# A change to a kernel

A Trainium2 kernel in raw Bass. Each change is traced through the code before it is run; then its result is given, and at the end why.

## The inputs

From the reference program:

~~~python
D_MODEL = 1024
BATCH = 1
SEQ = 256
DEPTH = 2
HEAD_DIM = 64
LRU_WIDTH = D_MODEL // 2
LRU_BLOCKS = LRU_WIDTH // HEAD_DIM
SB_HEADS = D_MODEL // 256
FOX_HEADS = D_MODEL // 256
SB_WIDTH = SB_HEADS * HEAD_DIM
FOX_WIDTH = FOX_HEADS * HEAD_DIM
D_MIX = LRU_WIDTH + SB_WIDTH + FOX_WIDTH
CONV_WIDTH = 4
LRU_C = 8.0
D_FF = 2816
Q_BLOCK = 128
N_SUB = 3
EPS = 1e-6
SPLIT_SIZES = (LRU_WIDTH, LRU_WIDTH,
               SB_WIDTH, SB_WIDTH, SB_WIDTH,
               FOX_WIDTH, FOX_WIDTH, FOX_WIDTH,
               FOX_HEADS)
N_IN = sum(SPLIT_SIZES)
SPLIT_POINTS = tuple(int(v) for v in np.cumsum(SPLIT_SIZES)[:-1])
CHUNK = 64
NEG_INF = -1e30
N_MIXERS = 4
GROUP_W = D_MODEL // N_MIXERS
D_MIX_2 = N_MIXERS * GROUP_W
POOL_WINDOWS = (2, 4, 8, 16)
N_POOL_GROUPS = len(POOL_WINDOWS)
POOL_GROUP = GROUP_W // N_POOL_GROUPS
CA_HEADS = GROUP_W // HEAD_DIM
CA_LEFT_CHUNKS = 8
CA_MAX_REL = 256
CA_REL_SIZE = CHUNK + CA_MAX_REL
SA_HEADS = GROUP_W // HEAD_DIM
def setup_inputs(seed=0):
    out = dict(first_inputs(seed))
    for name, value in second_inputs(seed + 1).items():
        if name != "x":
            out[name + "_2"] = value
    return out
def setup_inputs(seed=0):
    import zlib
    import numpy as np
    out = dict(_drawn_inputs(seed))
    spreads = {}
    factors = {'b_rgate': 8.0,
     'b_igate': 8.0,
     'g_mix_2': 3.311,
     'pool_scale_2': 4.66,
     'ca_rel_2': 2.877,
     'mla_g_cq_2': 8.0,
     'mla_g_ckv_2': 7.61,
     'g_group_2': 4.321,
     'g_ffn_2': 4.576}
    for name, (base, spread) in spreads.items():
        noise = np.random.default_rng([zlib.crc32(name.encode()), seed]).standard_normal(out[name].shape)
        drawn = base * np.exp(spread * noise) if base else spread * noise
        out[name] = jnp.asarray(drawn.astype(out[name].dtype))
    for name, factor in factors.items():
        out[name] = (out[name] * factor).astype(out[name].dtype)
    return out
~~~

## The kernel

This version passes the check below. Parts that the changes do not touch are left out, as marked.

~~~python
from contextlib import ExitStack
import numpy as np
import concourse.bass as bass
from concourse import mybir
F32 = mybir.dt.float32
F32R = mybir.dt.float32r
ALU = mybir.AluOpType
ACT = mybir.ActivationFunctionType
AX = mybir.AxisListType
D = 1024
S = 256
KD = 8
NF = 22
# ... lines 14 to 22 stand in the diff
LNEXP = "natural_log_exp_and_others"
def columns(spec):
    at, out = 0, {}
    for name, n in spec:
        out[name] = at
        at += n
    return out, at
# ... lines 30 to 41 left out
SUBS = [("ffn", 0, 0), ("mix1", 0, 1), ("ffn", 0, 2), ("ffn", 1, 0), ("mix1", 1, 1), ("ffn", 1, 2),
        ("mix2", 0, 0), ("ffn", 0, 1), ("mix2", 1, 0), ("ffn", 1, 1)]
NSUB = len(SUBS)
NTICK = {"ffn": 33, "mix1": 14, "mix2": 14}
FIRST_ADA = 8
ADA_N = (21, 3, 19, 19, 2, 18, 3, 20, 3, 4)
NADA = 120
FFN_AT = {n: j for j, n in enumerate(n for n in range(NSUB) if SUBS[n][0] == "ffn")}
ATT0 = {1: 0, 4: 2, 6: 4, 8: 10}
TR0 = {1: 0, 4: 3, 6: 6, 8: 15}
MIX_AT = {1: 0, 4: 1, 6: 2, 8: 3}
PROJ0 = {1: 0, 4: 10, 6: 20, 8: 30}
# ... lines 54 to 69 stand in the diff
        def sb(name, shape, dtype=F32):
            return ctx.enter_context(nc.sbuf_tensor(name, shape, dtype))
# ... lines 72 to 78 stand in the diff
        pad = sb("pad", [128, 16])
        WH = sb("WH", [128, NSPLIT, HALF], F32R)
        WL = sb("WL", [128, NSPLIT, HALF], F32R)
        WFH = sb("WFH", [128, 2, 32], F32R)
        WFL = sb("WFL", [128, 2, 32], F32R)
        SQ = sb("SQ", [128, KD, S])
        cn_at = nc.sbuf_base
        CN = sb("CN", [128, NCONST])
        identr, causalr, sbposr = (nc.alloc_sbuf_tensor_at(k + "r", [128, 128], F32R, offset=cn_at + 4 * CONST[k])
                                   for k in ("ident", "causal", "sbpos"))
        VC = sb("VC", [128, NVEC])
        MOD = sb("MOD", [128, 240])
        AB = sb("AB", [128, 96])
        SM_ = sb("SMALL", [128, 188])
        R = sb("R", [128, S])
        CB = sb("CB", [128, D])
        SCR_N = 22248
        scr_at = nc.sbuf_base
        SCR = sb("SCR", [128, SCR_N])
# ... lines 98 to 104 stand in the diff
        s_hi, s_lo, s_half = sem("s_hi"), sem("s_lo"), sem("s_half")
        s_cload, s_cb, s_mod, s_shift, s_modh = (sem("s_" + k) for k in ("cload", "cb", "mod", "shift", "modh"))
        s_astep, s_dstep = sem("s_astep"), sem("s_dstep")
        s_xr, s_xg, s_xgl, s_fss, s_frs, s_fa, s_fd = (sem("s_" + k) for k in ("xr", "xg", "xgl", "fss", "frs", "fa", "fd"))
        s_xt, s_x0, s_sq, s_ss, s_r = sem("s_xt"), sem("s_x0"), sem("s_sq"), sem("s_ss"), sem("s_r")
        s_xn, s_hh, s_hl = sem("s_xn"), sem("s_hh"), sem("s_hl")
        s_ab, s_yh, s_yl, s_psum, s_free, s_early = (sem("s_" + k) for k in ("ab", "yh", "yl", "psum", "free", "early"))
        s_pstep, s_lamr = sem("s_pstep"), sem("s_lamr")
        s_silu, s_glu, s_ah, s_al = sem("s_silu"), sem("s_glu"), sem("s_ah"), sem("s_al")
        s_op, s_x = sem("s_op"), sem("s_x")
        s_lam, s_lame, s_wfa, s_exact = sem("s_lam"), sem("s_lame"), sem("s_wfa"), sem("s_exact")
        s_prep, s_wfh, s_zero1, s_zero2 = sem("s_prep"), sem("s_wfh"), sem("s_zero1"), sem("s_zero2")
        s_proj = sem("s_proj")
        s_asc, s_amx, s_aex = sem("s_asc"), sem("s_amx"), sem("s_aex")
        s_atr, s_apt, s_apv = sem("s_atr"), sem("s_apt"), sem("s_apv")
        s_gnsq, s_gnss, s_gnr = sem("s_gnsq"), sem("s_gnss"), sem("s_gnr")
        s_gny, s_gnh, s_gnl = sem("s_gny"), sem("s_gnh"), sem("s_gnl")
        s_u, s_gate, s_gelusq, s_gelup, s_sig, s_lrut, s_lrue = (sem("s_" + k) for k in (
            "u", "gate", "gelusq", "gelup", "sig", "lrut", "lrue"))
        s_om, s_mult, s_ylru = sem("s_om"), sem("s_mult"), sem("s_ylru")
        s_wf, s_fabs, s_fln, s_F = sem("s_wf"), sem("s_fabs"), sem("s_fln"), sem("s_F")
        s_fxsq, s_fxss, s_fxr, s_fox = sem("s_fxsq"), sem("s_fxss"), sem("s_fxr"), sem("s_fox")
        s_z, s_zl, s_zs, s_cum, s_ze, s_spv, s_fsel = (sem("s_" + k) for k in ("z", "zl", "zs", "cum", "ze", "spv", "fsel"))
        s_tk, s_relu, s_wsum, s_sel = sem("s_tk"), sem("s_relu"), sem("s_wsum"), sem("s_sel")
        s_savt, s_sav, s_krp, s_gcq, s_msq, s_mss, s_mr, s_rq, s_mn, s_rope, s_qkr = (sem("s_" + k) for k in (
            "savt", "sav", "krp", "gcq", "msq", "mss", "mr", "rq", "mn", "rope", "qkr"))
        s_mq, s_mk, s_mv, s_mkv, s_mlamask, s_zcak = (sem("s_" + k) for k in ("mq", "mk", "mv", "mkv", "mlamask", "zcak"))
        s_pmix, s_poolmm = sem("s_pmix"), sem("s_poolmm")
        s_o, s_oss, s_od, s_ot, s_oh, s_ol = (sem("s_" + k) for k in ("o", "oss", "od", "ot", "oh", "ol"))
        s_op2, s_xp = sem("s_op2"), sem("s_xp")
# ... lines 135 to 149 left out
        units, UNIT0 = [], []
        for n, (kind, l, j) in enumerate(SUBS):
            UNIT0.append(len(units))
            if kind == "mix1":
                units += [(A[f"win{l}"][i], HALF) for i in range(8)] + [(A[f"winv{l}"][i], HALF) for i in range(2)]
                units += [(A[f"wout{l}"][i], HALF) for i in range(4)]
            elif kind == "mix2":
                units += [(A[f"win2_{l}"][i], HALF) for i in range(4)] + [(A[f"win2kv_{l}"], HALF // 2)]
                units += [(A[f"win2_{l}"][i], HALF) for i in (4, 5, 6)] + [(A[f"win2v_{l}"], HALF), (A[f"win2_{l}"][7], HALF)]
                units += [(A[f"wout2_{l}"][i], HALF) for i in range(4)]
            else:
# ... lines 161 to 182 stand in the diff
        class Scratch:
            at = 0
        def scr(n):
            a = Scratch.at
            Scratch.at += n
            assert Scratch.at <= SCR_N, Scratch.at
            return SCR[:, a:a + n]
        x_rows, xr_rows = (SCR[:, a:a + 2048].rearrange("p (t d) -> p t d", t=2) for a in (0, 2048))
        G6 = SCR[:, 2 * NF * S:2 * NF * S + 1536].rearrange("p (i s) -> p i s", i=6)
# ... lines 192 to 203 left out
        Scratch.at = max(Scratch.at, 2 * NF * S + 1536)
# ... lines 205 to 213 left out
        Scratch.at = SCR_N - 512
        JK = scr(256)
        DG = [scr(128) for _ in range(2)]
        Scratch.at = 0
# ... lines 218 to 242 left out
        Scratch.at = max(Scratch.at, 2 * NF * S + 1536)
# ... lines 244 to 247 left out
        TCA, TSA = [[v3(scr(1024), 4), v3(scr(512), 4)] for _ in range(2)]
        SW2 = scr(1792)
        PSR = scr(256)
        assert Scratch.at <= SCR_N - 512
        CAK = SQ[:, 0:4, :]
        OT = [SQ[:, 4 + i, :] for i in range(4)]
        XG = v3(SCR[:, 13000:15048], KD)
        OUT = SCR[:, 15200:17248].rearrange("p (t d) -> p t d", t=2)
# ... lines 256 to 261 stand in the diff
            n = 128 * (t + 1)
            return P2_SM[a % 2][:, 0:4 * n].rearrange("p (h k) -> p h k", h=4)
        def score_bank(n, b, t):
            w = 128 * (t + 1)
            return PS[:, b:b + t + 1, :].rearrange("p a s -> p (a s)").rearrange("p (h k) -> p h k", h=4)
        def depth_of(n):
            return NF if SUBS[n][0] == "ffn" else KD
        def down_half(n):
            return 2 * UNIT0[n + 1] - KD * depth_of(n) // 8
        def down_bank(n, c):
            return (4, 5, 0, 1, 2, 3, 4, 5)[c] if n + 1 < NSUB else (4, 5, 0, 1, 3, 4, 5, 3)[c]
# ... lines 273 to 284 left out
        def summed2(n, r, c):
            k, k0 = (len(ROUNDS[SUBS[n][0]][i]) for i in (r, 0))
            last = (k0 * KD if r else 0) + k * c + k - 1
            if last % 8 == 7:
                return s_half, down_half(n) + last // 8 + 1
            return s_op2, 8 * MIX_AT[n] + 4 * r + c // 2 + 1
        def out_banks(n, r):
            return ((0, 1, 4, 5) if SUBS[n][0] == "mix1" else (0, 1), (2, 3, 0, 1))[r]
        def out_bank2(n, r, c):
            banks = out_banks(n, r)
            return PS[:, banks[c % len(banks)], 0:256]
# ... lines 296 to 301 left out
        def gains_of(n):
            return f"gmix{SUBS[n][1]}" if SUBS[n][0] == "mix1" else f"ggroup{SUBS[n][1]}"
        block = ctx.enter_context(nc.Block())
        @block.sync
        def _(e):
            e.dma_start(VC[:, :], A["vecs"]).then_inc(s_vec, 16)
            e.dma_start(CN[:, FIRST:], A["consts"][:, FIRST:]).then_inc(s_const, 16)
            crow = A["crow"]
            def spread_c(v):
# ... lines 311 to 347 stand in the diff
                    e.wait_ge(done, g + 1)
                    e.dma_start(A["out"][128 * t:128 * t + 128, 512 * g:512 * g + 512],
                                OUT[:, t, 512 * g:512 * g + 512]).then_inc(s_out, 16)
            e.wait_ge(s_out, 64)
        @block.gpsimd
        def _(e):
# ... lines 354 to 362 left out
            for rows in (FQ[64:68, :, :], FK[96:100, :, :]):
                e.dma_start(rows.rearrange("p a s -> p (a s)"), A["onehead"]).then_inc(s_fsel, 16)
            def square_sums(m):
                for c in range(1, KD - 1):
# ... lines 367 to 369 left out
                    e.tensor_tensor(SQ[:, c, :], SQ[:, c - 1, :], SQ[:, c, :], ALU.add).then_inc(s_psum, 1)
            def softplus():
# ... lines 372 to 384 left out
                for m in (11, 9, 7, 5, 3, 1):
                    step(e.tensor_tensor(p_, p_, q_, ALU.mult))
                    step(ts(p_, p_, 1.0 / m, None, ALU.add))
                step(e.tensor_tensor(p_, p_, s_, ALU.mult))
                step(ts(p_, p_, 2.0, None, ALU.mult))
                step(e.tensor_tensor(p_, p_, z, ALU.add))
                for l in range(2):
                    ts(spl[:, 8 * l:8 * l + 4], p_[:, 4 * l:4 * l + 4], 8.0, None, ALU.mult)
                    ts(spl[:, 8 * l + 4:8 * l + 8], p_[:, 4 * l:4 * l + 4], -8.0, None, ALU.mult)
                    last = ts(SM_[:, 156 + l:157 + l], vec(f"gqk{l}"), 0.125, None, ALU.mult)
                last.then_inc(s_prep, 1)
# ... lines 396 to 405 stand in the diff
                    e.dma_start(SW2[:, 0:1536], A[f"mla{l}"]).then_inc(s_mlaw, 16)
                    e.dma_start(SW2[:, 1536:1792], A[f"poolw{l}"]).then_inc(s_poolw, 16)
                    row = A[f"pscale{l}"]
                    e.dma_start(PSR, bass.AP(tensor=row.tensor, offset=row.offset, ap=[[0, 128], [1, 256]])).then_inc(s_poolw, 16)
                    if l == 1:
                        e.wait_ge(s_asc, ATT0[6] + 6)
                    toeplitz(TCA, A[f"carel{l}"], s_toe_ca)
                    e.wait_ge(s_wsum, 2 * l + 2)
                    e.memset(CAK, 0.0).then_inc(s_zcak, 1)
                if n == 5:
# ... lines 416 to 420 left out
                    for i, buf in enumerate((QH, KH)):
                        e.dma_start(buf[96:99, :, :].rearrange("p a s -> p (a s)"), A["mlamask"][i]).then_inc(s_mlamask, 16)
# ... lines 423 to 426 left out
        def _(e):
            def mm(out, lhsT, rhs, start=True, stop=True, skip=False):
                return e.matmul(out, lhsT, rhs, start=start, stop=stop, skip_group_check=skip)
            def cols(i, n, out, first):
                wh, wl = (v3(w, KD) for w in half_of(i))
                e.wait_ge(s_hi, i + 1)
                if first:
                    if n > 0:
                        e.wait_ge(s_lo, i + 1)
# ... lines 436 to 440 left out
                    if n == 0:
                        e.wait_ge(s_lo, i + 1)
# ... lines 443 to 447 left out
                else:
# ... lines 449 to 451 left out
                    e.wait_ge(s_lo, i + 1)
# ... lines 453 to 462 left out
            def early(n, p, b):
                i = 2 * UNIT0[n] + p
                wh, wl = (v3(w, KD) for w in half_of(i))
                out = PS[:, b, 0:S + 2]
                if p == 0:
                    e.wait_ge(s_x, 8 * n - 3)
                e.wait_ge(s_hi, i + 1)
                if p == 3:
                    e.wait_ge(s_lo, i + 1)
                    for k in range(KD):
                        mm(out, wh[:, k, :], HH[:, k, 0:S + 2], start=k == 0, stop=False)
                        mm(out, wh[:, k, :], HL[:, k, 0:S + 2], start=False, stop=False)
                        mm(out, wl[:, k, :], HH[:, k, 0:S + 2], start=False, stop=k == KD - 1).then_inc(s_free if k < KD - 1 else s_half, 1)
# ... lines 476 to 482 left out
                e.wait_ge(s_lo, i + 1)
# ... lines 484 to 500 left out
            def tokens(n, u, b, freed, between):
                e.wait_ge(s_proj, PROJ0[n] + freed)
                for i in range(2):
                    h = 2 * UNIT0[n] + 2 * u + i
                    wh, wl = (v3(w, 4) for w in half_of(h))
                    e.wait_ge(s_hi, h + 1)
# ... lines 507 to 511 left out
                    e.wait_ge(s_lo, h + 1)
# ... lines 513 to 526 left out
            def out_round(n, r, between):
                ks, hr = ROUNDS[SUBS[n][0]][r], down_half(n) + r * len(ROUNDS[SUBS[n][0]][0])
                m8 = 8 * MIX_AT[n]
                for c in range(KD):
                    out = out_bank2(n, r, c)
                    if r == 0 and c >= len(out_banks(n, 0)):
                        e.wait_ge(s_xp, m8 + c + 1 - len(out_banks(n, 0)))
                    if r == 1 and c in (2, 3):
                        e.wait_ge(s_xp, m8 + c + 5)
                    if r == 1 and c >= 4:
                        e.wait_ge(s_x, 8 * n + c - 3)
                    for j, k in enumerate(ks):
                        i = len(ks) * c + j
                        h = hr + i // 8
                        wh, wl = (v3(w, KD) for w in half_of(h))
                        if i % 8 == 0:
                            e.wait_ge(s_hi, h + 1)
                        if c == 0 and SUBS[n][0] == "mix1" and k < 4:
                            e.wait_ge(s_gnl, 4 * SUBS[n][1] + k + 1)
# ... lines 546 to 549 left out
                        if i % 8 == 0:
                            e.wait_ge(s_lo, h + 1)
# ... lines 552 to 564 left out
            def token_sums(c):
                e.wait_ge(s_sq, 8 * NSUB - 8 + c + 1)
# ... lines 567 to 570 left out
            def out_proj(n, xh, xl, ready):
                kt = depth_of(n)
                h0 = down_half(n)
                for i in range(KD * kt):
                    c, k, g = i // kt, i % kt, i % 8
                    h = h0 + i // 8
                    wh, wl = (v3(w, KD) for w in half_of(h))
                    if g == 0:
                        e.wait_ge(s_hi, h + 1)
                    if k == 0 and chunk_ahead(n, c) >= 0:
                        e.wait_ge(s_x, 8 * n + chunk_ahead(n, c) + 1)
# ... lines 582 to 586 left out
                    if g == 0:
                        e.wait_ge(s_lo, h + 1)
# ... lines 589 to 602 left out
            def ffn(n):
                j = FFN_AT[n]
                for f in range(NF):
                    if f >= 5:
                        e.wait_ge(s_glu, NF * j + f - 4)
# ... lines 608 to 613 left out
                out_proj(n, lambda k: AH[:, k, :], lambda k: AL[:, k, :], lambda k: e.wait_ge(s_al, NF * j + k + 1))
# ... lines 615 to 740 left out
            def mixer2(n):
# ... lines 742 to 744 left out
                def latent(u, b, freed):
                    e.wait_ge(s_proj, p0 + freed)
                    out = PS[:, b, 0:256]
                    for i in range(2):
                        h = h0 + 2 * u + i
                        wh, wl = (v3(w, 4) for w in half_of(h))
                        e.wait_ge(s_hi, h + 1)
# ... lines 752 to 754 left out
                        e.wait_ge(s_lo, h + 1)
# ... lines 756 to 952 left out
        def _(e):
            count = {"step": 0, "half": 0}
# ... lines 955 to 959 left out
                e.preload_act_table_set(LNEXP)
            def hi_half(i):
                u = i // 2
# ... lines 963 to 972 stand in the diff
            def gained(m, c):
                e.wait_ge(s_x, 8 * m - 7 + c)
                if c == 0:
                    e.wait_ge(s_ab, m + 1)
                    shift = MOD[:, 24 * m:24 * m + 8].rearrange("p (k o) -> p k o", o=1).to_broadcast([128, KD, 2])
                    e.activation(HH[:, :, S:S + 2], shift, ACT.Copy)
                e.activation(HH[:, c, 0:S], X[:, c, :], ACT.Copy, scale=AB[:, 8 * m + c:8 * m + c + 1]).then_inc(s_yh, 1)
            def square(m, c):
                e.activation(SQ[:, c, :], X[:, c, :], ACT.Square).then_inc(s_sq, 1)
# ... lines 982 to 986 left out
            def normalised(m):
                for c in range(KD):
# ... lines 989 to 991 left out
                    else:
                        e.wait_ge(s_half, 2 * UNIT0[m] + 4)
                    e.activation(HH[:, c, 0:S], SQ[:, c, :], ACT.Identity, bias=MOD[:, 24 * m + c:24 * m + c + 1],
                                 scale=1.0).then_inc(s_hh, 1)
            def renewed(n, c):
                if c == KD - 1 and SUBS[n][0] == "ffn":
                    hi_half(2 * (UNIT0[n + 1] + 1))
                if n + 1 < NSUB:
# ... lines 1000 to 1007 stand in the diff
                for u in range(NTICK[SUBS[n][0]])[-depth_of(n) // 2:]:
                    if u > NF:
                        hi(UNIT0[n] + u + 1)
                    for c in ends_in(n, u - (NTICK[SUBS[n][0]] - depth_of(n) // 2)):
                        renewed(n, c)
            def ffn(n):
                j = FFN_AT[n]
                def rounded(f):
                    e.wait_ge(s_glu, NF * j + f + 1)
                    e.activation(AH[:, f, :], G6[:, 3 + f % 3, :], ACT.Copy).then_inc(s_ah, 1)
# ... lines 1018 to 1026 left out
                for f in range(2 if n > 0 else 0, NF):
# ... lines 1028 to 1035 left out
                    if n == 0 and f == 16:
                        e.wait_ge(s_const_rest, 16)
                        for exact, k in ((identr, "ident"), (causalr, "causal"), (sbposr, "sbpos")):
                            e.activation(exact[:, :], const(k), ACT.Copy).then_inc(s_exact, 1)
                    if f >= 3:
                        e.wait_ge(s_al, NF * j + f - 2)
                    e.wait_ge(s_half, 2 * (UNIT0[n] + f) + 2)
                    e.activation(G6[:, f % 3, :], PS[:, up_bank(f), 0:256], ACT.Silu).then_inc(s_silu, 1)
# ... lines 1044 to 1065 left out
            def tile_out(n, o):
                at, t = OTILES[SUBS[n][0]][o - OUT0[n]]
# ... lines 1068 to 1072 left out
            def mixer1(n):
# ... lines 1074 to 1076 left out
                def projected(u, out, b, scale=1.0):
                    e.wait_ge(s_half, h0 + 2 * u + 2)
                    e.activation(out, pair(b), ACT.Copy, scale=scale).then_inc(s_proj, 1)
# ... lines 1080 to 1102 left out
                def by_keys(r):
                    e.wait_ge(s_atr, r0 + r + 1)
                    e.activation(PT[:, r, :], PS[:, 6 + r % 2, :], ACT.Copy).then_inc(s_apt, 1)
# ... lines 1106 to 1171 left out
                for k in range(4):
                    e.wait_ge(s_gny, 4 * l + k + 1)
                    e.activation(YH[:, k, :], LG[:, k, :], ACT.Copy).then_inc(s_gnh, 1)
# ... lines 1175 to 1184 left out
                hi_half(2 * u0 + 24)
                tile_out(n, o0 + 2)
                hi_half(2 * u0 + 25)
                tile_out(n, o0 + 3)
# ... lines 1189 to 1196 stand in the diff
                a0, r0, p0, o0 = ATT0[n], TR0[n], PROJ0[n], OUT0[n]
                def landed_in(u):
                    e.wait_ge(s_half, h0 + 2 * u + 2)
                def projected(u, out, b, scale=1.0):
                    landed_in(u)
                    e.activation(out, pair(b), ACT.Copy, scale=scale).then_inc(s_proj, 1)
                def by_head(dst, b):
                    src = pair(b)
                    e.activation(dst[0:64, 0:4:2, :], src[0:64, :, :], ACT.Copy)
                    return e.activation(dst[0:64, 1:4:2, :], src[64:128, :, :], ACT.Copy)
# ... lines 1207 to 1213 left out
                def exponents2(a, t, scale, turns):
                    p3, s3, st = softmax2_of(a, t), score_bank(n, 2, t), stat[a % 2]
                    at = 4 if a < a0 + 2 else 0
# ... lines 1217 to 1222 left out
                def by_keys(r, kt, tiles):
                    e.wait_ge(s_atr, r + 1)
                    e.wait_ge(s_apv, tiles)
                    e.activation(PT2[:, kt, :], PS[:, 4 + r % 2, :], ACT.Copy).then_inc(s_apt, 1)
# ... lines 1227 to 1239 left out
                e.activation(SAK[64:128, 1, :], PS[0:64, 0, 0:256], ACT.Copy).then_inc(s_proj, 1)
# ... lines 1241 to 1250 left out
                e.activation(IW, v3(PS[:, 7, 0:256], 2)[:, :, 64:72], ACT.Copy, scale=float(8 ** -0.5 * 64 ** -0.5)).then_inc(s_sav, 1)
# ... lines 1252 to 1254 left out
                e.activation(CKV, PS[:, 0, 0:256], ACT.Copy).then_inc(s_proj, 1)
# ... lines 1256 to 1272 left out
                e.activation(MV, pair(7), ACT.Copy).then_inc(s_mkv, 1)
# ... lines 1274 to 1299 left out
                e.activation(CAK[64:128, 1:4:2, :], src[64:128, :, :], ACT.Copy).then_inc(s_proj, 1)
# ... lines 1301 to 1313 left out
                hi_half(2 * u0 + 24)
                tile_scale(n, o0 + 7)
                tile_out(n, o0 + 5)
                hi_half(2 * u0 + 25)
                tile_out(n, o0 + 6)
                tile_out(n, o0 + 7)
# ... lines 1320 to 1327 stand in the diff
            e.wait_ge(s_lam, 1)
            e.activation(SM_[:, 136:144], SM_[:, 128:136], ACT.Exp, scale=-1.0).then_inc(s_lame, 1)
            e.wait_ge(s_const, 16)
            e.wait_ge(s_xload, 16)
            for t in range(2):
                step(e.activation(xr_rows[:, t, :], x_rows[:, t, :], ACT.Square, accum_out=rs0[:, t:t + 1]))
            step(e.activation(rs0, rs0, ACT.Ln, bias=eps, scale=1.0 / D))
            step(e.activation(rs0, rs0, ACT.Exp, scale=-0.5))
            for t in range(2):
                e.activation(xr_rows[:, t, :], x_rows[:, t, :], ACT.Copy, scale=rs0[:, t:t + 1]).then_inc(s_xr, 1)
            for b in range(4):
                e.wait_ge(s_xt, b + 1)
                e.activation(X[:, 2 * b:2 * b + 2, :], pair(b), ACT.Copy).then_inc(s_x0, 1)
            for i in range(2):
                e.activation(WFH[:, i, :], vec(f"wf{i}", 0, 32), ACT.Copy).then_inc(s_wfa, 1)
            e.wait_ge(s_ab, 1)
            for c in range(KD):
# ... lines 1345 to 1347 left out
                else:
                    e.wait_ge(s_mod, 4 + c // 2 + 1)
# ... lines 1350 to 1369 left out
            e.activation(rs0, rs1, ACT.Copy).then_inc(s_frs, 1)
            for g in range(2):
                e.wait_ge(s_xt, 8 + g + 1)
                e.activation(OUT[:, 0, 512 * g:512 * g + 512], PS[:, (6, 0)[g], :], ACT.Copy, scale=rs1[:, 0:1]).then_inc(s_fa, 1)
        @block.vector
        def _(e):
# ... lines 1376 to 1382 left out
            def tt(out, a, b, op):
                return e.tensor_tensor(out, a, b, op)
            def stt(out, a, s, b, op0, op1):
                return e.scalar_tensor_tensor(out=out, in0=a, scalar=s, in1=b, op0=op0, op1=op1)
            def lo_half(i):
                u = i // 2
                if u >= len(units):
                    return
# ... lines 1391 to 1406 stand in the diff
                    ins.then_inc(s_mod, 1)
                elif i < 4:
                    ins.then_inc(s_shift, 1)
                elif i >= FIRST_ADA:
# ... lines 1411 to 1417 stand in the diff
            def gains(m):
                g = vec(f"gnorm{m // 3}", 8 * (m % 3), 8) if m < 6 else vec((f"g2mix{(m - 6) // 2}", f"gffn{(m - 6) // 2}")[m % 2], 0, 8)
                e.wait_ge(s_mod, 12 * m + 8 if m > 0 else 4)
                stt(AB[:, 8 * m:8 * m + 8], MOD[:, 24 * m + 8:24 * m + 16], 1.0, g, ALU.add, ALU.mult).then_inc(s_ab, 1)
            def norm(m):
                e.wait_ge(s_r, m)
                for c in range(KD):
                    gain = AB[:, 8 * m + c:8 * m + c + 1]
                    stt(SQ[:, c, :], X[:, c, :], gain, R[:, :], ALU.mult, ALU.mult).then_inc(s_xn, 1)
            def normalised(m):
                for k in range(KD):
                    e.wait_ge(s_hh, 8 * m + k + 1)
                    stt(HL[:, k, 0:S], SQ[:, k, :], MOD[:, 24 * m + k:24 * m + k + 1], HH[:, k, 0:S].bitcast(F32), ALU.add,
                        ALU.subtract).then_inc(s_hl, 1)
            def gained(m, c):
                e.wait_ge(s_yh, 8 * m - 7 + c)
                if c == 0:
                    shift = MOD[:, 24 * m:24 * m + 8].rearrange("p (k o) -> p k o", o=1).to_broadcast([128, KD, 2])
                    tt(HL[:, :, S:S + 2], shift, HH[:, :, S:S + 2].bitcast(F32), ALU.subtract)
                stt(HL[:, c, 0:S], X[:, c, :], AB[:, 8 * m + c:8 * m + c + 1], HH[:, c, 0:S].bitcast(F32), ALU.mult,
                    ALU.subtract).then_inc(s_yl, 1)
            def early(n, u, out):
                e.wait_ge(s_r, n)
                e.wait_ge(s_half, 2 * (UNIT0[n] + u) + 2)
                b = PS[:, 2 + 2 * u:4 + 2 * u, :]
                e.tensor_copy(SM_[:, 160 + 2 * u:162 + 2 * u].rearrange("p (a o) -> p a o", o=1), b[:, :, S:S + 1])
                tt(out, b[:, :, 0:S], R.rearrange("p (o s) -> p o s", o=1).to_broadcast([128, 2, S]), ALU.mult).then_inc(s_early, 1)
            def gates(n):
                gcol = MOD[:, 24 * n + 16:24 * n + 24]
                e.wait_ge(s_mod, 12 * n + 12)
# ... lines 1448 to 1453 left out
            def residual(n, c):
                e.wait_ge(*summed(n, c))
                stt(X[:, c, :], PS[:, down_bank(n, c), 0:256], MOD[:, 24 * n + 16 + c:24 * n + 17 + c], X[:, c, :], ALU.mult,
                    ALU.add).then_inc(s_x, 1)
            def down(n):
                kind = SUBS[n][0]
                gates(n)
                first = NTICK[kind] - depth_of(n) // 2
                for t in range(first, NTICK[kind]):
                    if t > NF:
                        lo(UNIT0[n] + t + 1)
                    for c in ends_in(n, t - first):
                        residual(n, c)
                        if n == NSUB - 1 and c == KD - 1:
                            e.wait_ge(s_x, 8 * NSUB)
                            ts(XG[:, c, :], X[:, c, :], vec("gfinal", c), None, ALU.mult, None).then_inc(s_xgl, 1)
                        if n + 1 < NSUB:
                            gained(n + 1, c)
                    ada(n, t)
            def ffn(n):
# ... lines 1474 to 1487 stand in the diff
                    lo_half(2 * UNIT0[n] + 4)
                    normalised(n)
                    lo_half(2 * UNIT0[n] + 5)
                    early(n, 0, G6[:, 0:2, :])
                    early(n, 1, G6[:, 4:6, :])
                for f in range(2 if n > 0 else 0, NF):
# ... lines 1494 to 1508 stand in the diff
                e.wait_ge(s_oss, o + 1)
                if o >= OUT0[n] + 2:
                    e.wait_ge(s_ot, o - 1)
                ts(DG[o % 2], ident1, SM_[:, 114 + o % 2:115 + o % 2], None, ALU.mult, None).then_inc(s_od, 1)
            def tile_rest(n, o):
                at, t = OTILES[SUBS[n][0]][o - OUT0[n]]
                q = slice(128 * t, 128 * t + 128)
                e.wait_ge(s_oh, o + 1)
                for c in range(2):
                    last = stt(YL[:, at + c, q], PS[:, turn_bank(n, o), 256 + 128 * c:384 + 128 * c], vec(gains_of(n), at + c),
                               YH[:, at + c, q].bitcast(F32), ALU.mult, ALU.subtract)
                last.then_inc(s_ol, 1)
            def partial(n, c):
# ... lines 1522 to 1527 stand in the diff
                a0, r0, p0, o0 = ATT0[n], TR0[n], PROJ0[n], OUT0[n]
                cw, cbv = VEC[f"convw{l}"], VEC[f"convb{l}"]
                F0, F1 = FT[0:4, 0, :], FT[0:4, 1, :]
                def conv(i):
                    e.wait_ge(s_proj, p0 + i // 2 + 1)
                    step(ts(U[:, i, :], LX[:, i, 3:259], VC[:, cw + 12 + i:cw + 13 + i], VC[:, cbv + i:cbv + i + 1],
                            ALU.mult, ALU.add))
                    for j in (2, 1):
                        step(stt(U[:, i, :], LX[:, i, j:j + 256], VC[:, cw + 4 * j + i:cw + 4 * j + i + 1], U[:, i, :],
                                 ALU.mult, ALU.add))
                    stt(U[:, i, :], LX[:, i, 0:256], VC[:, cw + i:cw + i + 1], U[:, i, :], ALU.mult, ALU.add).then_inc(s_u, 1)
# ... lines 1539 to 1546 left out
                def maxima(t):
                    e.wait_ge(s_asc, a0 + t + 1)
                    e.tensor_reduce(stat[t][:, 0:4], score_bank(n, (2, 4)[t], t), AX.X, ALU.max, negate=True).then_inc(s_amx, 1)
# ... lines 1550 to 1584 left out
                tt(GT, GT, LG, ALU.mult).then_inc(s_gelup, 1)
# ... lines 1586 to 1590 left out
                stt(F1, F0, -1.0, F0, ALU.mult, ALU.max).then_inc(s_fabs, 1)
# ... lines 1592 to 1597 left out
                stt(TT, q, 1.0, TT, ALU.add, ALU.mult).then_inc(s_om, 1)
# ... lines 1599 to 1611 left out
                tt(LG, U, GT, ALU.mult).then_inc(s_ylru, 1)
# ... lines 1613 to 1622 left out
                for k in range(4):
                    stt(LG[:, k, :], LG[:, k, :], vec(f"gmix{l}", k), GT[:, 0, :], ALU.mult, ALU.mult).then_inc(s_gny, 1)
# ... lines 1625 to 1627 left out
                for k in range(4):
                    e.wait_ge(s_gnh, 4 * l + k + 1)
                    tt(YL[:, k, :], LG[:, k, :], YH[:, k, :].bitcast(F32), ALU.subtract).then_inc(s_gnl, 1)
# ... lines 1631 to 1645 left out
                partial(n, 3)
                diagonal(n, o0 + 2)
                diagonal(n, o0 + 3)
                lo_half(2 * u0 + 24)
                partial(n, 4)
                tile_rest(n, o0 + 2)
                partial(n, 5)
                tile_rest(n, o0 + 3)
                lo_half(2 * u0 + 25)
# ... lines 1655 to 1672 stand in the diff
                a0, r0, p0, o0 = ATT0[n], TR0[n], PROJ0[n], OUT0[n]
                rq = SM_[:, 118:120]
                def index_sum(t):
                    m = 128 * (t + 1)
# ... lines 1677 to 1679 left out
                    for h in range(8):
                        e.wait_ge(s_relu, 6 * l + (h // 4 + 1 if t == 0 else 3 + h // 2))
                        ins = stt(sc, rl[:, h, :], IW[:, t, h:h + 1], chunk_of[t] if h == 0 else sc, ALU.mult, ALU.add)
# ... lines 1683 to 1694 left out
                def selected(t):
# ... lines 1696 to 1698 left out
                    ts(WKR[t][:, :], wk, BIG, -BIG, ALU.mult, ALU.add).then_inc(s_sel, 1)
                def key_turn():
# ... lines 1701 to 1706 left out
                    tt(KH[64:96, :, :], k1.rearrange("p (o s) -> p o s", o=1).to_broadcast([32, 4, 256]),
                       k2.rearrange("p (o s) -> p o s", o=1).to_broadcast([32, 4, 256]), ALU.add).then_inc(s_qkr, 1)
# ... lines 1709 to 1718 left out
                def latent_norm():
                    e.wait_ge(s_mr, l + 1)
                    stt(CKV, CKV, vec(f"gckv{l}"), MSQ[:, 3, :], ALU.mult, ALU.mult).then_inc(s_mn, 1)
# ... lines 1722 to 1741 left out
                def pooled(t, o):
                    e.wait_ge(s_poolmm, 2 * l + t + 1)
                    tile_free(o)
                    tt(OT[o % 4], PS[:, 6, 0:256], PSR, ALU.mult).then_inc(s_o, 1)
                def pool_sums(part):
# ... lines 1747 to 1757 left out
                    else:
# ... lines 1759 to 1762 left out
                        tt(U2, U2, PU[:, :, 16:272], ALU.subtract).then_inc(s_pmix, 1)
# ... lines 1764 to 1818 left out
                partial(n, 0)
                share(n, 1)
                lo_half(2 * u0 + 23)
                attended2(a0 + 3, o0 + 5)
                partial(n, 1)
                diagonal(n, o0 + 5)
                maxima2(a0 + 5, 1)
                attended2(a0 + 4, o0 + 6)
                partial(n, 2)
                share(n, 2)
# ... lines 1829 to 1861 stand in the diff
            ada_half(4, 0)
            ada_half(4, 1)
            e.wait_ge(s_lame, 1)
            step(ts(SM_[:, 164:172], SM_[:, 136:144], 2.0, None, ALU.add, None))
            ts(SM_[:, 128:136], vec("lam", 0, 8), -1.0, 0.0, ALU.mult, ALU.max)
            e.reciprocal(SM_[:, 164:172], SM_[:, 164:172]).then_inc(s_lamr, 1)
            for i in range(5, 8):
                ada_half(i, 0)
                ada_half(i, 1)
            gains(0)
            def first_remainder(k):
                e.wait_ge(s_hh, k + 1)
                tt(HL[:, k, 0:S], SQ[:, k, :], HH[:, k, 0:S].bitcast(F32), ALU.subtract).then_inc(s_hl, 1)
# ... lines 1875 to 1932 left out
def lay_out(a):
    def panels(w, n, half=128):
# ... lines 1935 to 1950 left out
    for l in range(2):
# ... lines 1952 to 1991 left out
        part, at = {}, 0
# ... lines 1993 to 2027 left out
def program(nc, arrays):
    A = {}
    for name, x in arrays.items():
        A[name] = nc.dram_tensor("in_" + name, x.shape, F32, kind="ExternalInput").ap()
    A["out"] = nc.dram_tensor("out", (256, 1024), F32, kind="ExternalOutput").ap()
# ... lines 2033 to 2041 left out
~~~

## The check

Each version is built for the chip and then run in the instruction-level simulator with its race detector on. The run must end, and the outputs must be finite and agree with the reference within bounds. A version can fail by a data race, a semaphore race, a deadlock, NaN or inf, wrong values, a read of memory that it has not written, or a refusal by the build. The simulator fills memory that was never written with NaN and refuses most reads of bytes that still belong to an earlier tile. The race detector takes semaphore waits and drains, with what follows from them, as order. Queue order serves between TensorE's matmuls and transposes, except in the row-tile case below; on another engine it does not order a compute instruction's write after an earlier compute instruction's read, whatever the distance. It also counts as data races, when nothing orders them, two engines on one PSUM bank and 32-partition quadrant, reads included; two matmuls from different row tiles of one tiling mode into one bank and quadrant; and two Pool instructions in which different Q7 cores both read or both write the same 16 partitions, the cores being counted from each operand's start partition. A wait on an engine's compute instruction covers its earlier compute instructions. Most reads of SBUF or PSUM bytes last written under another tensor's name are refused, padding included.

## Change 1, to the kernel above

~~~diff
--- before.py
+++ after.py
@@ -14,9 +14,8 @@
 EPS = 1e-6
 BIG = 2.0 ** 100
 LOWEST = -3.0e38
-SLOT = 2048
 HALF = 1024
-NSLOT = 4
+NSLOT = 8
 NSPLIT = 4
 TOPK = 64
 GELU_C = 0.7978845608028654
@@ -54,16 +53,13 @@
 ROUNDS = {"mix1": ((0, 1, 2, 3), (6, 7, 4, 5)), "mix2": ((6, 7, 0, 1), (4, 5, 2, 3))}
 OTILES = {"mix1": ((6, 0), (6, 1), (4, 0), (4, 1)), "mix2": ((6, 0), (0, 0), (6, 1), (0, 1), (4, 0), (4, 1), (2, 0), (2, 1))}
 OUT0 = {1: 0, 4: 4, 6: 8, 8: 16}
-ADA_AT = {"mix1": (7, 7, 8, 8, 9, 10), "mix2": (9, 9, 10, 10, 10, 11)}
+SHARE_AT = {"mix1": (17, 17, 19, 19, 21, 23), "mix2": (21, 22, 23, 23, 25, 25)}
+def half_panel(n, q):
+    return FIRST_ADA + sum(ADA_N[:n]) + q // 2, q % 2
 def ada_halves(n, t):
-    first = FIRST_ADA + sum(ADA_N[:n])
     halves = range(2 * ADA_N[n])
-    if SUBS[n][0] == "ffn":
-        ticks = NF - 3 if n == NSUB - 1 else NTICK["ffn"] - 3
-        at = [q for q in halves if 3 + q * ticks // len(halves) == t]
-    else:
-        at = [q for q in halves if ADA_AT[SUBS[n][0]][q] == t]
-    return [(first + q // 2, q % 2) for q in at]
+    ticks = NF - 3 if n == NSUB - 1 else NTICK["ffn"] - 3
+    return [half_panel(n, q) for q in halves if 3 + q * ticks // len(halves) == t]
 def build(nc, A):
     ctx = ExitStack()
     with ctx:
@@ -72,7 +68,7 @@
         def sem(name):
             return ctx.enter_context(nc.semaphore(name))
         PS = ctx.enter_context(nc.psum_tensor("PS", [128, 8, 512], F32))
-        ring = sb("ring", [128, NSLOT, SLOT])
+        ring = sb("ring", [128, NSLOT, HALF])
         X = sb("X", [128, KD, S])
         HH = sb("HH", [128, KD, 320], F32R)
         HL = sb("HL", [128, KD, 320], F32R)
@@ -98,7 +94,6 @@
         AH = nc.alloc_sbuf_tensor_at("AH", [128, NF, S], F32R, offset=scr_at)
         AL = nc.alloc_sbuf_tensor_at("AL", [128, NF, S], F32R, offset=scr_at + 4 * NF * S)
         s_slot = [sem(f"s_slot{i}") for i in range(NSLOT)]
-        s_ada = [sem(f"s_ada{j}") for j in range(2)]
         s_const, s_const_rest, s_vec, s_xload = sem("s_const"), sem("s_const_rest"), sem("s_vec"), sem("s_xload")
         s_gates, s_mlaw, s_poolw = sem("s_gates"), sem("s_mlaw"), sem("s_poolw")
         s_toe_sa, s_toe_ca, s_out = sem("s_toe_sa"), sem("s_toe_ca"), sem("s_out")
@@ -161,22 +156,25 @@
                 up, down = (f"up{l}{j // 2}", f"down{l}{j // 2}") if n < 6 else (f"ffn13_{l}", f"ffn2_{l}")
                 units += [(A[up][i], HALF) for i in range(NF)] + [(A[down][i], HALF) for i in range(11)]
         UNIT0.append(len(units))
-        used_up = [("unit", 0, 0)]
-        for n in range(NSUB):
-            for t in range(NTICK[SUBS[n][0]]):
-                if UNIT0[n] + t + 1 < len(units):
-                    used_up.append(("unit", UNIT0[n] + t + 1, 0))
-                used_up += [("ada", i, j) for i, j in ada_halves(n, t)]
+        loads = [("ada", (i + 4) % 8, j) for i in range(FIRST_ADA) for j in range(2)] + [("half", 0, 0), ("half", 1, 0)]
+        for n, (kind, _, _) in enumerate(SUBS):
+            for t in range(NTICK[kind]):
+                for j in range(2):
+                    h = 2 * (UNIT0[n] + t + 1) + j
+                    if h < 2 * len(units):
+                        loads.append(("half", h, 0))
+                    if kind != "ffn":
+                        loads += [("ada", *half_panel(n, q)) for q in range(2 * ADA_N[n]) if SHARE_AT[kind][q] == h - 2 * UNIT0[n]]
+                if kind == "ffn":
+                    loads += [("ada", i, j) for i, j in ada_halves(n, t)]
+        place = {load: p for p, load in enumerate(loads)}
         def ada_source(i):
             return (f"ada{i // 36}", i % 36) if i < 72 else (f"mod{(i - 72) // 24}", (i - 72) % 24)
-        def unit_landed(i):
-            return s_slot[i % 3], 16 * (2 + i // 3 + 1)
-        def unit_at(i):
-            return ring[:, i % 3, :]
-        def ada_landed(i, j):
-            return (s_slot[i % 4], 16 * ((i + 4) % 8 // 4 + 1)) if i < FIRST_ADA else (s_ada[j], 16 * (i - FIRST_ADA + 1))
-        def ada_at(i, j):
-            return ring[:, i % 4 if i < FIRST_ADA else 3, D * j:D * j + D]
+        def landed(load):
+            p = place[load]
+            return s_slot[p % NSLOT], 16 * (p // NSLOT + 1)
+        def slot_of(load):
+            return ring[:, place[load] % NSLOT, :]
         def half_of(i):
             n = units[i // 2][1]
             return WH[:, i % NSPLIT, 0:n], WL[:, i % NSPLIT, 0:n]
@@ -256,6 +254,8 @@
         stat = [SM_[:, 32 + 16 * i:48 + 16 * i] for i in range(4)]
         spl = SM_[:, 96:112]
         rs0, rs1 = SM_[:, 0:2], SM_[:, 2:4]
+        def first_rank(i):
+            return (i + 4) % 8 if i < FIRST_ADA else i
         def softmax_of(t):
             return v3(P_SM[t], 4)
         def softmax2_of(a, t):
@@ -311,37 +311,29 @@
                 row = bass.AP(tensor=crow.tensor, offset=crow.offset + D * v, ap=[[0, 128], [1, D]])
                 e.dma_start(CB[:, :], row).then_inc(s_cload, 16)
             spread_c(0)
-            def load_unit(i):
-                source, n = units[i]
-                e.dma_start(unit_at(i)[:, 0:2 * n], source).then_inc(s_slot[i % 3], 16)
-            def load_half(i, j):
-                name, k = ada_source(i)
-                e.dma_start(ada_at(i, j), A[name][k][:, D * j:D * j + D]).then_inc(s_ada[j], 16)
-            for p in range(FIRST_ADA):
-                i = (p + 4) % 8
-                if p >= 4:
-                    e.wait_ge(s_mod, p - 3)
-                name, k = ada_source(i)
-                e.dma_start(ring[:, p % 4, :], A[name][k]).then_inc(s_slot[p % 4], 16)
-                if p == 2:
+            for p, (kind, i, j) in enumerate(loads):
+                if p >= NSLOT:
+                    was, o, side = loads[p - NSLOT]
+                    if was == "half":
+                        e.wait_ge(s_lo, o + 1)
+                    elif o < FIRST_ADA:
+                        e.wait_ge(s_mod, first_rank(o) + 1)
+                    elif side == 0:
+                        e.wait_ge(s_modh, o - FIRST_ADA + 1)
+                    else:
+                        e.wait_ge(s_mod, o + 1)
+                    if (o, side) == (71, 1):
+                        spread_c(1)
+                if kind == "ada":
+                    name, k = ada_source(i)
+                    e.dma_start(ring[:, p % NSLOT, :], A[name][k][:, D * j:D * j + D]).then_inc(s_slot[p % NSLOT], 16)
+                else:
+                    source, w = units[i // 2]
+                    at = w * (i % 2)
+                    e.dma_start(ring[:, p % NSLOT, 0:w], source[:, at:at + w]).then_inc(s_slot[p % NSLOT], 16)
+                if p == 5:
                     e.dma_start(x_rows, A["x"].rearrange("(t p) d -> p t d", p=128)).then_inc(s_xload, 16)
-            for i in range(3):
-                e.wait_ge(s_mod, 4 + i + 1)
-                load_unit(i)
-            e.wait_ge(s_mod, 8)
-            load_half(FIRST_ADA, 0)
-            load_half(FIRST_ADA, 1)
-            for v, (kind, i, j) in enumerate(used_up):
-                if kind == "unit":
-                    if i + 3 < len(units):
-                        e.wait_ge(s_lo, 2 * i + 2)
-                        load_unit(i + 3)
-                elif i + 1 < NADA:
-                    e.wait_ge(*((s_modh, i - FIRST_ADA + 1) if j == 0 else (s_mod, i + 1)))
-                    if (i, j) == (71, 1):
-                        spread_c(1)
-                    load_half(i + 1, j)
-                if v == 3:
+                if p == 28:
                     e.dma_start(CN[:, 0:FIRST], A["consts"][:, 0:FIRST]).then_inc(s_const_rest, 16)
             for g in range(2):
                 for t, done in enumerate((s_fa, s_fd)):
@@ -396,10 +388,17 @@
                 for l in range(2):
                     e.wait_ge(s_wfa, l + 1)
                     e.tensor_tensor(WFL[:, l, :], vec(f"wf{l}", 0, 32), WFH[:, l, :].bitcast(F32), ALU.subtract).then_inc(s_wfh, 1)
+            def remainders(n):
+                j = FFN_AT[n]
+                for f in range(NF):
+                    e.wait_ge(s_ah, NF * j + f + 1)
+                    e.tensor_tensor(AL[:, f, :], G6[:, 3 + f % 3, :], AH[:, f, :].bitcast(F32), ALU.subtract).then_inc(s_al, 1)
             softplus()
             for n, (kind, l, _) in enumerate(SUBS):
                 if n > 0:
                     e.wait_ge(s_xn, 8 * n + 1)
+                if kind == "ffn":
+                    remainders(n)
                 if kind == "mix1":
                     e.dma_start(SW1[:, :], A[f"gates{l}"]).then_inc(s_gates, 16)
                 if kind == "mix2":
@@ -963,10 +962,10 @@
                 if u >= len(units):
                     return
                 w = units[u][1]
-                e.wait_ge(*unit_landed(u))
+                e.wait_ge(*landed(("half", i, 0)))
                 if i >= NSPLIT:
                     e.wait_ge(s_half, i - NSPLIT + 1)
-                e.activation(half_of(i)[0], unit_at(u)[:, w * (i % 2):w * (i % 2) + w], ACT.Copy).then_inc(s_hi, 1)
+                e.activation(half_of(i)[0], slot_of(("half", i, 0))[:, 0:w], ACT.Copy).then_inc(s_hi, 1)
             def hi(u):
                 hi_half(2 * u)
                 hi_half(2 * u + 1)
@@ -1000,8 +999,6 @@
                     gained(n + 1, c)
                 e.wait_ge(s_x, 8 * n + c + 1)
                 square(n + 1, c)
-                if c == KD - 1 and SUBS[n][0] != "ffn":
-                    hi_half(2 * (UNIT0[n + 1] + 1))
                 if n + 1 == NSUB and c < KD - 1:
                     e.activation(XG[:, c, :], X[:, c, :], ACT.Copy, scale=vec("gfinal", c)).then_inc(s_xg, 1)
             def down(n):
@@ -1189,8 +1186,10 @@
                 hi(u0 + 13)
                 for c in range(KD):
                     renewed(n, c)
-                    if c in (2, 4):
-                        hi_half(2 * u0 + 28 + (c - 2) // 2)
+                    if c == 2:
+                        hi_half(2 * u0 + 28)
+                for h in (29, 30):
+                    hi_half(2 * u0 + h)
             def mixer2(n):
                 l = SUBS[n][1]
                 u0, h0 = UNIT0[n], 2 * UNIT0[n]
@@ -1320,8 +1319,10 @@
                 hi(u0 + 13)
                 for c in range(KD):
                     renewed(n, c)
-                    if c in (2, 4):
-                        hi_half(2 * u0 + 28 + (c - 2) // 2)
+                    if c == 2:
+                        hi_half(2 * u0 + 28)
+                for h in (29, 30):
+                    hi_half(2 * u0 + h)
             e.wait_ge(s_cload, 16)
             e.activation(CB[:, :], CB[:, :], ACT.Silu).then_inc(s_cb, 1)
             lnexp()
@@ -1391,16 +1392,16 @@
                 w = units[u][1]
                 wh, wl = half_of(i)
                 e.wait_ge(s_hi, i + 1)
-                tt(wl, unit_at(u)[:, w * (i % 2):w * (i % 2) + w], wh.bitcast(F32), ALU.subtract).then_inc(s_lo, 1)
+                tt(wl, slot_of(("half", i, 0))[:, 0:w], wh.bitcast(F32), ALU.subtract).then_inc(s_lo, 1)
             def lo(u):
                 lo_half(2 * u)
                 lo_half(2 * u + 1)
             def ada_half(i, j):
                 if (i, j) == (72, 0):
                     e.wait_ge(s_cb, 2)
-                e.wait_ge(*ada_landed(i, j))
+                e.wait_ge(*landed(("ada", i, j)))
                 bias = vec(f"bada{i // 36}", 2 * (i % 36) + j) if i < 72 else vec(f"bmod{(i - 72) // 24}", 2 * ((i - 72) % 24) + j)
-                w = ada_at(i, j)
+                w = slot_of(("ada", i, j))
                 ins = e.tensor_tensor_reduce(out=w, in0=w, in1=CB[:, :], scale=1.0, scalar=bias, op0=ALU.mult, op1=ALU.add,
                                              accum_out=MOD[:, 2 * i + j:2 * i + j + 1])
                 if j == 1:
@@ -1411,7 +1412,7 @@
                     ins.then_inc(s_modh, 1)
             def share(n, q):
                 if q < 2 * ADA_N[n]:
-                    ada_half(FIRST_ADA + sum(ADA_N[:n]) + q // 2, q % 2)
+                    ada_half(*half_panel(n, q))
             def ada(n, t):
                 for i, j in ada_halves(n, t):
                     ada_half(i, j)
@@ -1474,14 +1475,13 @@
                 j = FFN_AT[n]
                 def product(f):
                     e.wait_ge(s_silu, NF * j + f + 1)
+                    if f >= 3:
+                        e.wait_ge(s_al, NF * j + f - 2)
                     if n > 0 and f < 2:
                         ins = stt(G6[:, 3 + f, :], G6[:, 4 * f + 1, :], SM_[:, 161 + 2 * f:162 + 2 * f], G6[:, 4 * f, :], ALU.add, ALU.mult)
                     else:
                         ins = tt(G6[:, 3 + f % 3, :], PS[:, up_bank(f), 256:512], G6[:, f % 3, :], ALU.mult)
                     ins.then_inc(s_glu, 1)
-                def remainder(f):
-                    e.wait_ge(s_ah, NF * j + f + 1)
-                    tt(AL[:, f, :], G6[:, 3 + f % 3, :], AH[:, f, :].bitcast(F32), ALU.subtract).then_inc(s_al, 1)
                 if n > 0:
                     lo(UNIT0[n] + 1)
                     norm(n)
@@ -1494,15 +1494,11 @@
                     lo(UNIT0[n] + f + 1)
                     if n > 0 and f == 2:
                         product(0)
-                        remainder(0)
                     if f > 0:
                         product(f - 1)
                     ada(n, f)
-                    if f > 0:
-                        remainder(f - 1)
                 product(NF - 1)
                 lo_half(2 * (UNIT0[n] + NF + 1))
-                remainder(NF - 1)
                 lo_half(2 * (UNIT0[n] + NF + 1) + 1)
                 down(n)
             def diagonal(n, o):
@@ -1522,6 +1518,23 @@
                 e.wait_ge(*summed2(n, 0, c))
                 stt(X[:, c, :], out_bank2(n, 0, c), MOD[:, 24 * n + 16 + c:24 * n + 17 + c], X[:, c, :], ALU.mult,
                     ALU.add).then_inc(s_xp, 1)
+            def renewal(n):
+                u0 = UNIT0[n]
+                lo_half(2 * u0 + 26)
+                e.wait_ge(s_xp, 8 * MIX_AT[n] + 8)
+                for c in range(KD):
+                    e.wait_ge(*summed2(n, 1, c))
+                    stt(X[:, c, :], out_bank2(n, 1, c), MOD[:, 24 * n + 16 + c:24 * n + 17 + c], X[:, c, :], ALU.mult,
+                        ALU.add).then_inc(s_x, 1)
+                    if c == 2:
+                        lo_half(2 * u0 + 27)
+                    elif c > 0:
+                        gained(n + 1, 0 if c == 1 else c - 2 if c == 3 else c - 1)
+                    if c == 3:
+                        gained(n + 1, 2)
+                        lo_half(2 * u0 + 28)
+                gained(n + 1, KD - 1)
+                lo_half(2 * u0 + 29)
             def mixer1(n):
                 l = SUBS[n][1]
                 u0 = UNIT0[n]
@@ -1655,18 +1668,7 @@
                 partial(n, 6)
                 partial(n, 7)
                 gains(n + 1)
-                lo(u0 + 13)
-                e.wait_ge(s_xp, 8 * MIX_AT[n] + 8)
-                for c in range(KD):
-                    e.wait_ge(*summed2(n, 1, c))
-                    stt(X[:, c, :], out_bank2(n, 1, c), MOD[:, 24 * n + 16 + c:24 * n + 17 + c], X[:, c, :], ALU.mult,
-                        ALU.add).then_inc(s_x, 1)
-                    if c == 3:
-                        lo_half(2 * u0 + 28)
-                    if c > 0:
-                        gained(n + 1, c - 1)
-                gained(n + 1, KD - 1)
-                lo_half(2 * u0 + 29)
+                renewal(n)
             def mixer2(n):
                 l = SUBS[n][1]
                 u0 = UNIT0[n]
@@ -1829,33 +1831,22 @@
                 tile_rest(n, o0 + 4)
                 diagonal(n, o0 + 6)
                 partial(n, 3)
+                share(n, 3)
                 attended2(a0 + 5, o0 + 7)
                 lo_half(2 * u0 + 24)
                 partial(n, 4)
                 tile_rest(n, o0 + 5)
                 diagonal(n, o0 + 7)
-                share(n, 3)
                 partial(n, 5)
+                lo_half(2 * u0 + 25)
                 tile_rest(n, o0 + 6)
+                partial(n, 6)
                 share(n, 4)
-                lo_half(2 * u0 + 25)
-                partial(n, 6)
                 tile_rest(n, o0 + 7)
+                partial(n, 7)
                 share(n, 5)
-                partial(n, 7)
                 gains(n + 1)
-                lo(u0 + 13)
-                e.wait_ge(s_xp, 8 * MIX_AT[n] + 8)
-                for c in range(KD):
-                    e.wait_ge(*summed2(n, 1, c))
-                    stt(X[:, c, :], out_bank2(n, 1, c), MOD[:, 24 * n + 16 + c:24 * n + 17 + c], X[:, c, :], ALU.mult,
-                        ALU.add).then_inc(s_x, 1)
-                    if c == 3:
-                        lo_half(2 * u0 + 28)
-                    if c > 0:
-                        gained(n + 1, c - 1)
-                gained(n + 1, KD - 1)
-                lo_half(2 * u0 + 29)
+                renewal(n)
             e.wait_ge(s_vec, 16)
             stt(SM_[:, 128:136], vec("lam", 0, 8), -1.0, vec("lam", 0, 8), ALU.mult, ALU.max).then_inc(s_lam, 1)
             e.wait_ge(s_cb, 1)
~~~

### Trace

1. Hunks, in order.
- `NSLOT` goes from 4 to 8 and `SLOT` disappears. `ADA_AT` becomes `SHARE_AT`, with a new `half_panel`.
- `ring` becomes [128, 8, 1024], and the two `s_ada` semaphores go.
- `loads`, `place`, `landed` and `slot_of` replace the `unit_*` and `ada_*` address helpers. `first_rank` is added.
- The sync loader becomes one loop over `loads`.
- Pool gains `remainders(n)`, which writes `AL` and increments `s_al`.
- ACT: `hi_half` reads the new slots. In the mixers, halves 29 and 30 move after all `renewed` calls.
- DVE: `lo_half` and `ada_half` read the new slots. `product` gains an `s_al` wait and `remainder` goes.
- DVE: `renewal(n)` replaces both mixer tails, and mixer2's shares and `lo_half(2 * u0 + 25)` move.

2. Space and names. The ring was 4·2048·4 = 32768 bytes per partition and is 8·1024·4 = 32768 now. Semaphores change by +4 −2. The visible declarations stay below the 256 on the core, of which some are reserved. Panel halves are D = 1024 wide, exactly a slot. A half is w = 1024 or 512, taken from `source[:, at:at + w]`, and the old load of `0:2 * n` shows that the source is 2w wide. Readers take `[:, 0:w]`, so no unwritten byte is read.

3. Is each load unique and complete? The start gives panels 4,5,6,7,0,1,2,3, two halves each (p = 0..15), then weight halves 0 and 1 (p = 16, 17). Sub 0, t = 0 gives halves 2 and 3. Its last tick t = 32 gives 2·33 and 67, which are the next sub's 0 and 1, and that sub starts at relative 2. `ADA_N` sums to 112, plus 8 is 120. Mixer shares at relative 17..25 lie within the 2..29 produced. No duplicate key arises, and the last sub drops h beyond `2 * len(units)`.

4. Are slots released correctly? Load p waits on load p−8. For a half, `s_lo >= o + 1` follows the DVE's wait `s_hi >= i + 1`, so both readers are done. First panels use `s_mod >= first_rank(o) + 1`: panel 4 gives 1, panel 0 gives 5. The side-1 increment follows side 0 on the DVE, so it covers both sides. Later panels use `s_modh >= o - 7` for side 0 and `s_mod >= o + 1` for side 1, matching the increments. Only one DMA is in flight per slot semaphore, since the previous landing was waited for before its release. That meets the skill's DMA-page warning about two DMAs sharing one semaphore.

5. Could the loader deadlock? In sub 0, p = 18 (half 2) waits for `s_mod` 6, and p = 22 (half 6) for `s_mod` 8, no stricter than the old unit loads. In an FFN the DVE takes `lo(UNIT0[n] + f + 1)` and then `ada(n, f)`, the same order as the loads. With at most four loads a tick, eight loads reach back about two ticks. At the last tick `renewed(n, 7)` on ACT wants half 2U'+2. With one panel half at t = 32, eight back is around t = 30 or 31, consumed before the DVE waits for `s_yh`.

6. Mixer2 order: loads run 21, a0, 22, a1, 23, a2, a3, 24, 25, a4, a5, 26..30. The printed DVE tail has share 1, 23, share 2, share 3, 24, 25, share 4, share 5, 26. Half 30 waits for 24 and half 25 waits for 21, both earlier. Mixer1's share calls are left out. Its list (17, 17, 19, 19, 21, 23) equals the old positions 7, 7, 8, 8, 9, 10 converted to halves.

7. `spread_c(1)` follows the `s_mod >= 72` wait eight loads after (71, 1). The intervening loads wait only on earlier consumption. `ada_half(72, 0)` still waits for `s_cb` 2, so neither a stale `CB` nor a cycle appears.

8. `renewal`: c = 1 gives gained 0; c = 2 gives `lo_half` 27; c = 3 gives gained 1, gained 2 and `lo_half` 28; c = 4..7 give gained 3..6; then gained 7 and half 29. All eight come in order. PE needs half 27 only at round 1, c = 6, and chunks 0..2 need halves 24 and 25. `lo_half` 28 needs ACT's half 28, issued after `renewed(2)`, which needs `s_x` 8n+3. That was given at c = 2. `hi_half` 29 and 30 want `s_half` 2u0+26 and +27, reached without DVE's half 29. The cycle does not close.

9. DVE moves in mixer2: `lo_half(25)` before `tile_rest(o0 + 6)` waits for ACT's `hi_half(25)`, which follows `tile_scale(o0 + 7)` and `tile_out(o0 + 5)`. Those concern diagonals 5 and 7 and attended tile 7, already issued by the DVE. Their bodies are partly left out.

10. Pool remainders. Operands are SBUF only, all starting at partition 0, legal for GpSimd, with no Q7 core crossing. Each f waits for `s_ah`, which follows `s_glu`. Does overwriting `G6[:, 3 + f % 3]` race with the Pool read? Product 3 waits for `s_al` 1 (remainder 0), product 12 for 10 (remainder 9), product 21 for 19 (remainder 18). ACT's silu 3 overwrites `G6[0]` behind the same wait, which reaches product 0's read. At the next FFN, PE's down matmuls waited for all 22 `s_al`, and `early` waits for later `s_half`. `AH` and `AL` reuse follows the same chain.

11. Does Pool arrive in time? `softplus()` precedes remainders 0 and feeds on startup values as far as printed. Each later FFN's remainders follow `s_xn >= 8n + 1`, given by `norm(n)` before its products. Square sums are wanted only during the down projection, after the remainders. Product's new wait is no stricter than silu f's own `s_al` wait, so it adds no cycle.

12. Waits lost with `remainder`: for n > 0, product 1 reads `G6[:, 5]` and product 2 writes `G6[:, 5]`. DVE queue order does not serve here, and f = 2 has no `s_al` wait. Formerly `remainder(1)` waited for `s_ah` 2, hence for product 1. Now `lo(UNIT0[n] + 4)` comes between and waits for ACT's `s_hi`. If ACT performs `rounded(1)` (wait `s_glu` 2) in its tick 2, before that `hi`, the order stands. Those ACT lines are left out. The loader route does not help: half 2U+9 waits only for consumption before product 1. This remains open, though rounding tile f−1 in tick f would be the counterpart of the DVE loop.

13. Other self-orders: `product` reads `SM_` from `early` behind `s_silu`, unchanged; `lo_half` writes `WL` only after `s_hi` following `s_half`. Both remain ordered.

14. Weighing: slots, counts and order agree everywhere printed. The riskiest new access is Pool's read of `G6` against the next product, closed by `e.wait_ge(s_al, NF * j + f - 2)` for f ≥ 3. The f = 2 overwrite depends on the unprinted position of `rounded(1)`. A data race there is the chief alternative; the forecast is a pass.

Verdict before the run: it passes the check (chance of passing: 70 in 100).

### Result

The version passed the check. It also gave the right result on a Trainium2 chip.

## Why change 1 passed

A near version deadlocked:

~~~text
DeadlockException: Deadlock detected!
simulate(): machine quiescent with 10 timeline(s) still parked — deadlock:
  Core 0: DVE waits for an instruction of its own.
  Core 0: DVE is stuck at I-23386 (TensorScalarPtr, kernel.py:1387): s_mod (Sem123) is 115 and must be >= 116. DVE I-23954 (ISA, kernel.py:1405) would add 1, but comes 2 instructions after this wait, on the same engine; 4 more instructions would add to it.
  Core 0: PE is stuck at I-14877 (EventSemaphore, just before kernel.py:428): s_x (Sem156) is 64 and must be >= 65. DVE I-23393 (TensorScalarPtr, kernel.py:1387) would add 1, but comes 5 instructions after I-23386, where DVE is stuck; 15 more instructions would add to it.
[cut]
~~~

From that version to this one:

~~~diff
--- before.py
+++ after.py
@@ -1845,6 +1845,6 @@
                 tile_rest(n, o0 + 7)
                 partial(n, 7)
+                share(n, 5)
                 gains(n + 1)
-                share(n, 5)
                 renewal(n)
             e.wait_ge(s_vec, 16)
~~~

The deciding place is the tail of mixer2 at n = 8. `gains(n + 1)` waits for `s_mod >= 12 * m + 8`, which for m = 9 is 116. It reads `MOD` columns 224 to 231, and column 231 is written by side 1 of panel 115.

The first eight entries of `ADA_N` sum to 105, so sub 8 owns panels 113 to 115. `share(8, 5)` computes panel 115, side 1, and gives the 116th increment of `s_mod`. Here `share(n, 5)` stands before `gains(n + 1)` on the same engine, so the wait is already met.

The near version had the two lines swapped. DVE then stopped at I-23386 with `s_mod` at 115. I-23954, which would add 1, came two instructions later on the same engine. PE's wait for `s_x` 65 (64 seen) followed, because the first update of `X` in `renewal(8)` was never reached.

The swap is harmless at n = 6. `gains(7)` needs 92, and `s_mod` already stands at 92 before `share(6, 5)`, which raises it to 93.

The deciding rule comes from the code's counts and the message: a wait cannot be met by an increment that its own engine issues later.

The trace in hindsight. The forecast was right. Steps 4, 6, 8 and 10 carried it: slot release, mixer2's load order, the `renewal` order and Pool's `G6` reads. Their numbers recount correctly. 

The trace left out the near fault. Step 6 lists "share 4, share 5, 26" without `gains(n + 1)`, and no step tests 12·9 + 8 = 116 against the shares moved before it. Step 14 put the chief risk in `G6` instead.

Step 12 rested on left-out ACT lines, and step 9 partly on left-out bodies. The simulator run reported neither a race at `G6[:, 5]` nor a deadlock in the moved halves, which settles those doubts for the checker.

To carry over. When work that increments a semaphore is moved within one engine's program, compute each nearby wait's threshold for every sub that uses the code, and check that the increments issued before it reach that number. Here n = 6 tolerates the swap and n = 8 does not.
